# A change to a kernel

A Trainium2 kernel in raw Bass. Each change is traced through the code before it is run; then its result is given, and at the end why.

## The inputs

From the reference program:

~~~python
D_MODEL = 1024
BATCH = 1
SEQ = 512
DEPTH = 1
N_HEADS = 8
N_KV_HEADS = 2
HEAD_DIM = 64
GQA_GROUP = N_HEADS // N_KV_HEADS
ATTN_DIM = N_HEADS * HEAD_DIM
KV_DIM = N_KV_HEADS * HEAD_DIM
WINDOW = 128
ATTN_BLOCK = 128
ROT_DIM = HEAD_DIM // 4
ROPE_THETA = 500000.0
CONV_DIM = D_MODEL // 2
CONV_WIDTH = 3
SPLIT_SIZES = (ATTN_DIM, KV_DIM, KV_DIM, CONV_DIM, CONV_DIM, CONV_DIM, D_MODEL, D_MODEL)
PROJ_WIDTH = sum(SPLIT_SIZES)
SPLIT_POINTS = tuple(int(v) for v in np.cumsum(SPLIT_SIZES)[:-1])
N_GROUPS = 4
EXPERTS_PER_GROUP = 8
N_EXPERTS = N_GROUPS * EXPERTS_PER_GROUP
TOP_K = 2
D_FF_EXPERT = D_MODEL // 4
MOE_BLOCK = 128
NORM_EPS = 1e-6
MASK_VALUE = -1e30
DEPTH_2 = 2
GRID_W = 64
Q_BLOCK = 128
ROPE_THETA_2 = 10000.0
EPS = 1e-6
A_HEADS = 8
A_KV_HEADS = 2
B_HEADS = 8
B_Q_RANK = 384
B_KV_RANK = 256
B_NOPE = 64
B_ROPE = 32
B_V = 64
C_HEADS = 16
C_WIN_ROWS = 8
C_WIN_COLS = 16
D_FF = 4 * D_MODEL
A_Q = A_HEADS * HEAD_DIM
A_KV = A_KV_HEADS * HEAD_DIM
def setup_inputs(seed=0):
    out = dict(first_inputs(seed))
    for name, value in second_inputs(seed + 1).items():
        if name != "x":
            out[name + "_2"] = value
    return out
def setup_inputs(seed=0):
    import zlib
    import numpy as np
    out = dict(_drawn_inputs(seed))
    spreads = {}
    factors = {'q_norm_g': 7.567,
     'k_norm_g': 8.0,
     'attn_sink': 8.0,
     'b_router_group': 7.907,
     'b_router_expert': 5.142,
     'norm_mix_2': 4.155,
     'ev_a_q_norm_2': 8.0,
     'ev_a_k_norm_2': 8.0,
     'ev_b_q_norm_2': 8.0,
     'ev_b_kv_norm_2': 8.0,
     'od_rpb_2': 7.115}
    for name, (base, spread) in spreads.items():
        noise = np.random.default_rng([zlib.crc32(name.encode()), seed]).standard_normal(out[name].shape)
        drawn = base * np.exp(spread * noise) if base else spread * noise
        out[name] = __import__('jax').numpy.asarray(drawn.astype(out[name].dtype))
    for name, factor in factors.items():
        out[name] = (out[name] * factor).astype(out[name].dtype)
    return out
~~~

## The kernel

This version passes the check below. Parts that the changes do not touch are left out, as marked.

~~~python
from contextlib import ExitStack
import numpy as np
import concourse.bass as bass
from concourse import mybir
F = mybir.dt.float32
R = mybir.dt.float32r
I32 = mybir.dt.int32
U32 = mybir.dt.uint32
ALU = mybir.AluOpType
ACT = mybir.ActivationFunctionType
AX = mybir.AxisListType.X
T = 512
D = 1024
# ... lines 14 to 18 left out
NE = 32
NP = NE // 2
IN1, CONV, GATE, OUT1 = 0, 6, 18, 50
IN2, LOWC, ROT, UQ, UK, UV, EVO = 58, 64, 69, 70, 78, 82, 83
# ... lines 23 to 30 left out
def after(e, sem, n):
    if n > 0:
        e.wait_ge(sem, n)
class Steps:
    def __init__(self, sem):
        self.sem, self.n = sem, 0
    def add(self, instruction):
        self.n += 1
        instruction.then_inc(self.sem, 1)
class Heads:
    def __init__(self, pairs, unit0, pair0, kbs, scale, out_banks, sink=False, mask=None, sets=2, lag=2):
        self.pairs, self.unit0, self.pair0, self.kbs, self.sets = pairs, unit0, pair0, kbs, sets
        self.scale, self.out_banks, self.sink, self.mask = scale, out_banks, sink, mask
# ... lines 44 to 53 left out
def program(nc, A):
    ctx = ExitStack()
    with ctx:
        def sem(name):
            return ctx.enter_context(nc.semaphore(name))
        def at(name, shape, dt, kb):
            return nc.alloc_sbuf_tensor_at(name, shape, dt, offset=BASE + int(kb * KB))
        banks = ctx.enter_context(nc.psum_tensor("bank", [128, 8, 512], F))
        bank = [banks[:, i, :] for i in range(8)]
        X = at("X", [128, 8, T], F, 0)
        H = [at(f"H{i}", [128, 2, 8, T], R, 16 + 32 * i) for i in range(2)]
        raw = [at(f"raw{i}", [128, 1024], F, 80 + 4 * i) for i in range(6)]
        whi = [at(f"whi{i}", [128, 1024], R, k) for i, k in enumerate((104, 112, 116))]
        wlo = [at(f"wlo{i}", [128, 1024], R, k) for i, k in enumerate((108, 120, 124))]
# ... lines 68 to 76 left out
        keep = at("keep", [128, 96], F, 132.25)
        idx = at("idx", [128, 2, NP], U32, 132.75)
# ... lines 79 to 82 left out
        GO = at("GO", [128, 4, 32], F, 134.75)
        fl = at("fl", [128, 1], F, 135.25)
        fli = at("fli", [1, 1], I32, 135.375)
        tok = at("tok", [128, 8, 2], F, 135.5)
# ... lines 87 to 93 stand in the diff
        qF = at("qF", [128, 4, T], F, 144)
        kF = at("kF", [128, T], F, 152)
        vF = at("vF", [128, 4, 128], F, 154)
        ropeF = at("ropeF", [128, 2, T], F, 156)
# ... lines 98 to 102 left out
        H1 = H[1][:, :, :, :].rearrange("p a k t -> p (a k) t")
        PTF = [[at("PTF0", [128, 5, 256], F, 174), at("PTF1", [128, 5, 256], F, 187.5)],
               [at("PTF2", [128, 5, 256], F, 192.5), at("PTF3", [128, 5, 256], F, 197.5)]]
        PbF = [at(f"PbF{i}", [128, 384], F, k) for i, k in enumerate((138, 139.5, 141, 142.5, 156, 157.5))]
        M1 = at("M1", [128, 2, 8, T], R, 144)
# ... lines 108 to 110 left out
        GU = [at(f"GU{i}", [128, 8, 512], F, k) for i, k in enumerate((64, 144, 16, 32, 80, 176, 112))]
        DN = [at(f"DN{i}", [128, 2, 1024], F, k) for i, k in enumerate((48, 56, 96, 104, 192, 168))]
        lgs = at("lgs", [36, T], F, 200)
        rows = [at(f"rows{b}", [128, D], F, 160 + 4 * b) for b in range(4)]
        onehot = at("onehot", [128, 8, CAP], F, 200)
        M = at("M", [128, 8, 3, NE], F, 136)
        hb = [at(f"hb{i}", [128, D], F, k) for i, k in enumerate((140, 164))]
        hT = at("hT", [128, 8, 128], F, 160)
        yb = [at(f"yb{i}", [128, D], F, k) for i, k in enumerate((136, 200))]
        hid = at("hid", [128, 256], F, 133.5)
# ... lines 121 to 130 stand in the diff
        off = [202.0]
        def small(name, *shape):
            n = int(np.prod(shape))
# ... lines 134 to 152 left out
        CH = at("CH", [128, 2, 5, T], R, 182)
# ... lines 154 to 189 left out
        def turned(h, PT, b):
            lo, hi = h.kbs[b]
# ... lines 192 to 216 left out
        s_dn, s_hb, s_y = ([sem(f"s_{n}{i}") for i in range(k)] for n, k in (("dn", 6), ("hb", 2), ("y", 2)))
        s_gu = s_x[:7]
        s_hrow, s_out = sem("s_rows_stored"), sem("s_stored")
        s_yg = [sem(f"s_yg{b}") for b in range(4)]
        s_tabB, s_tabQ = sem("s_ropeB"), sem("s_turn")
        s_bia = [[sem(f"s_bia{hd}{part}") for part in range(3)] for hd in range(2)]
        s_hi, s_lo, s_tile, s_free = sem("split_hi"), sem("split_lo"), sem("tile_done"), sem("bank_freed")
# ... lines 224 to 233 left out
        s_lg, s_lgs, s_lt, s_rowt, s_rows = sem("logits"), sem("logits_out"), sem("logits_turned"), sem("rows_turned"), sem("rows_out")
        s_rt, s_rta, s_as, s_rk, s_map, s_slot, s_idx = sem("route_vec"), sem("route_act"), sem("chosen"), sem("ranks"), sem("maps"), sem("slot_sums"), sem("slot_tokens")
        s_fl, s_flp, s_flag = sem("over_sum"), sem("over_mm"), sem("over")
        s_zset = sem("zero_set")
# ... lines 238 to 244 stand in the diff
            sem("factor_ready"), sem("factor_col_mm"), sem("factor_col"), sem("k_copies"), sem("v_product"), sem("v_scaled"))
        s_relu, s_usq, s_uhi, s_ulo = sem("relu"), sem("relu_squared"), sem("u_hi"), sem("u_lo")
        own_act, own_vec = Steps(sem("act_step")), Steps(sem("vec_step"))
        def three(e, out, c, k, m, hi, lo, first, last, turned=False):
            wh = whi[c % 3][:, k * m:(k + 1) * m]
            wl = wlo[c % 3][:, k * m:(k + 1) * m]
            e.matmul(out, wh, hi, start=first, stop=False)
            e.matmul(out, wh, lo, start=False, stop=False)
            return e.matmul(out, wl, hi, start=False, stop=last)
        def product(e, c, n, tiles):
            e.wait_ge(s_lo, c + 1)
            count = len(tiles)
            for k, (hi, lo) in enumerate(tiles):
                last = three(e, bank[n][:, :], c, k, 128, hi, lo, k == 0, k == count - 1)
            last.then_inc(s_tile, 1)
        def products(e, cs, ns, tiles, k0, k1, ready, n0):
            for k in range(k0, k1):
                e.wait_ge(ready, n0 + k + 1)
                hi, lo = tiles[k]
                for c, n in zip(cs, ns):
                    if k == 0:
                        e.wait_ge(s_lo, c + 1)
                    last = three(e, bank[n][:, :], c, k, 128, hi, lo, k == 0, k == 7)
                    if k == 7:
                        last.then_inc(s_tile, 1)
        def slices(e, c, n, tiles, k0, k1):
            if k0 == 0:
                e.wait_ge(s_lo, c + 1)
            for k in range(k0, k1):
                hi, lo = tiles[k]
# ... lines 275 to 292 left out
        def heads_tensor(e, h, q, k, v, v_ready, ready, PT, Pb):
# ... lines 294 to 309 left out
            for t in range(h.end):
                if t < h.n:
                    pi, b = h.step(t)
                    lo, hi = h.kbs[b]
# ... lines 314 to 321 left out
                if u >= 0:
                    pi, b = h.step(u)
                    lo, hi = h.kbs[b]
# ... lines 325 to 338 left out
        def tensor_front(e):
# ... lines 340 to 412 left out
            for n in range(8):
                b, hf = n // 2, n % 2
# ... lines 415 to 426 left out
            slot_map(e, 2, 2, 3, 2 * NP).then_inc(s_slot, 1)
            e.wait_ge(s_fl, 1)
            e.matmul(bank[6][0:1, 0:1], fl[:, 0:1], ones[:, 0:1], start=True, stop=True).then_inc(s_flp, 1)
        def slot_map(e, n, a0, a1, c0):
            e.wait_ge(s_map, n)
            for i in range(8):
                for j in range(2):
                    last = e.matmul(bank[7][64 * j:64 * j + 64, c0:c0 + (a1 - a0) * NP], onehot[:, i, :],
                                    M[:, i, a0:a1, :].rearrange("p a (n j) -> p a n j", j=2)[:, :, :, j],
                                    start=i == 0, stop=i == 7, skip_group_check=True)
            return last
        def turn_rows_tensor(e, p):
            e.wait_ge(s_hb[p % 2], 16 * (p // 2 + 1))
            for hf in range(2):
                if p:
                    e.wait_ge(s_hTv, p)
                else:
                    e.wait_ge(s_rows, 8)
                for k in range(4):
                    i = 4 * hf + k
                    last = e.transpose(bank[hf][:, k * 128:(k + 1) * 128], hb[p % 2][:, i * 128:(i + 1) * 128], ident[:, :])
                last.then_inc(s_ht, 1)
        def tensor_experts(e):
            turn_rows_tensor(e, 0)
            for p in range(NP):
                out = bank[2 + p % 2]
                e.wait_ge(s_hTv, p + 1)
                for x in (2 * p, 2 * p + 1):
# ... lines 455 to 460 stand in the diff
                last.then_inc(s_up, 1)
                if p + 1 < NP:
                    turn_rows_tensor(e, p + 1)
                e.wait_ge(s_hid, p + 1)
                after(e, s_hidT, p)
                e.transpose(bank[4][:, 0:128], hid[:, 0:128], ident[:, :])
                e.transpose(bank[4][:, 128:256], hid[:, 128:256], ident[:, :]).then_inc(s_hidt, 1)
                e.wait_ge(s_hidT, p + 1)
                for x in (2 * p, 2 * p + 1):
                    e.wait_ge(s_dn[x % 6], 16 * (x // 6 + 1))
                for h2 in range(2):
                    after(e, s_yv if h2 else s_ya, p)
                    for k in range(2):
                        for j in range(2):
                            last = e.matmul(bank[5 + h2][64 * j:64 * j + 64, :], hidT[:, k, 64 * j:64 * j + 64],
# ... lines 476 to 498 stand in the diff
            for n in range(8):
                after(e, r_xg, n - 3)
                for k in range(4):
                    i = 4 * (n % 2) + k
                    last = e.transpose(ups[n % 4][:, k * 128:(k + 1) * 128], orow[n // 2][:, i * 128:(i + 1) * 128], ident[:, :])
                last.then_inc(r_xt, 1)
            e.wait_ge(r_xg, 8)
            for x in range(NE):
                s = x % 2
                e.wait_ge(r_dg, x + 1)
                after(e, r_hid, 2 * x)
                e.matmul(gate[:, :], ones[:, :], odg[:, :], start=True, stop=True).then_inc(r_gate, 1)
                e.wait_ge(r_w[s], 32 * (x // 2 + 1))
                for m in range(2):
                    for j in range(2):
                        after(e, r_took, 4 * (x - 1) + 2 * m + j + 1)
# ... lines 515 to 519 left out
                for i in range(8):
                    n = (8 * x + i) % 3
                    after(e, r_add, 8 * x + i - 2)
                    for k in range(2):
# ... lines 524 to 529 stand in the diff
            products(e, (58, 59, 60), (0, 1, 2), n3, 0, 8, s_hlo, 8)
            square_sum(e, 2)
            for i in range(5):
                if i:
# ... lines 534 to 553 left out
            for t in heads_tensor(
                    e, hA, lambda pi, hd, b: qA[64 * hd:64 * hd + 64, pi, b * 128:(b + 1) * 128],
                    lambda pi, hd, lo, hi: kA[64 * hd:64 * hd + 64, lo * 128:hi * 128],
# ... lines 557 to 596 left out
            for t in heads_tensor(
# ... lines 598 to 601 left out
                if t == 1:
                    e.wait_ge(s_lo, UV + 1)
                    for b, n in enumerate(UV_BANKS):
# ... lines 605 to 609 left out
                        for k in range(2):
                            hi, lo = (CH[:, a, 3 + k, b * 128:(b + 1) * 128] for a in range(2))
# ... lines 612 to 664 left out
        def project_tensor(e, c0, tiles, nxt, f0, n0):
            for i in range(2, 8):
                c = c0 + i
                if i == 2:
                    e.wait_ge(s_pta, 48 if c0 == EVO else 80)
                    e.wait_ge(s_ptv, 48 if c0 == EVO else 80)
# ... lines 671 to 673 left out
            e.wait_ge(s_free, freed(c0 + 5))
# ... lines 675 to 695 left out
        def split_hi(e, last):
            while act_split[0] <= min(last, END - 1):
                c = act_split[0]
                kt, m = chunks[c][1:]
                e.wait_ge(s_raw[c % 6], 16 * (c // 6 + 1))
                after(e, s_tile, c - 2)
                if c == IN2:
                    e.wait_ge(s_dnm, 2 * NP - 4)
                e.copy(whi[c % 3][:, 0:kt * m], raw[c % 6][:, 0:kt * m]).then_inc(s_hi, 1)
                act_split[0] += 1
        def scale_hi(e, n, i, Hn, gname):
            e.activation(Hn[:, 0, i, :], X[:, i, :], ACT.Identity, bias=0.0, scale=col(gname, i)).then_inc(s_hhi, 1)
# ... lines 708 to 714 left out
        def root(e, j, n, fine):
# ... lines 716 to 718 left out
            e.activation(rbc[:, :], rbc[:, :], ACT.Exp, scale=-0.5).then_inc(s_rexp if fine else s_rbc, 1)
# ... lines 720 to 724 left out
        def head_root(e, i, g, Z, fine):
# ... lines 726 to 729 left out
            e.activation(s[:, :], s[:, :], ACT.Exp, scale=-0.5).then_inc(s_hrt, 1)
# ... lines 731 to 733 left out
        def heads_scalar(e, h, PT, Pb, hi_out, view=None):
            def out(pi):
                src = bank[h.out_banks[pi % len(h.out_banks)]][:, :]
                e.wait_ge(s_pv, h.pair0 + pi + 1)
                e.copy(hi_out(pi), view(src) if view else src).then_inc(s_oh, 1)
            for t in range(h.end):
                if t < h.n:
                    pi, b = h.step(t)
                    lo, hi = h.kbs[b]
                    nk = (hi - lo) * 128
                    s = st[t % 4]
                    for hd in range(2):
# ... lines 746 to 750 left out
                        e.activation(pb[:, 0:nk], src[:, 0:nk], ACT.Exp, bias=s[:, hd:hd + 1],
                                     scale=-1.0 if h.mask else 1.0, accum_out=s[:, 2 + hd:3 + hd]).then_inc(s_ex, 1)
# ... lines 753 to 757 left out
                if u >= 0:
                    pi, b = h.step(u)
                    lo, hi = h.kbs[b]
# ... lines 761 to 770 left out
        def scalar_front(e):
# ... lines 772 to 787 left out
            def conv_mid(i):
                e.wait_ge(s_u, i + 1)
                e.activation(cf[3 * (i % 2) + 2][:, :], upad[i % 2][:, 1:T + 1], ACT.Identity, bias=col("cvb", i),
                             scale=col("cv1", i)).then_inc(s_cv1, 1)
            def conv_out(i):
                e.wait_ge(s_cv, i + 1)
                e.copy(conv_hi(i), cf[3 * (i % 2)][:, :]).then_inc(s_chi, 1)
# ... lines 795 to 806 left out
            for i in range(8):
# ... lines 808 to 814 left out
                e.copy(M1[:, 0, i, :], gm[4 * (i % 2) + 1][:, :]).then_inc(s_mhi, 1)
            e.preload_act_table_set("natural_log_exp_and_others")
            for i in range(8):
                split_hi(e, min(OUT1 + max(i + 2, 4), IN2 - 1))
# ... lines 819 to 821 left out
            own_act.add(e.activation(rc, bank[4][:, 0:4], ACT.Ln, bias=col("eps"), scale=1.0 / D))
            e.wait_ge(own_act.sem, own_act.n)
            e.activation(rc, rc, ACT.Exp, scale=-0.5).then_inc(s_rbc, 1)
            e.wait_ge(s_rbc, 2)
            e.wait_ge(s_tile, OUT1 + 8)
            for n in range(8):
                b, hf = n // 2, n % 2
                e.wait_ge(s_rowt, n + 1)
                e.activation(rows[b][:, hf * 512:(hf + 1) * 512], bank[n % 4][:, :], ACT.Copy, bias=0.0,
                             scale=rc[:, b:b + 1]).then_inc(s_rows, 1)
                if hf:
                    e.wait_ge(s_rows, n + 1)
                    e.dma_start(A["hrow"][b * 128:(b + 1) * 128, :], rows[b][:, :]).then_inc(s_hrow, 16)
            e.wait_ge(s_rt, 1)
            e.activation(gd[:, :, :], gd[:, :, :], ACT.Exp).then_inc(s_rta, 1)
            e.wait_ge(s_rt, 2)
# ... lines 838 to 853 stand in the diff
            e.preload_act_table_set("silu_and_others")
            for x in range(NE):
                for m in range(2):
# ... lines 857 to 859 left out
            e.wait_ge(r_add, 8 * NE)
        def scalar_back(e):
            for i in range(8):
                e.wait_ge(s_comb, i + 1)
                scale_hi(e, 8, i, H[0], "gm0")
            for i in range(8):
                square(e, 2, i)
            split_hi(e, 63)
            root(e, 2, 7, True)
            for i in range(5):
                e.wait_ge(s_free, 58 + i + 1)
                head_square(e, i, 5 + i, ZA)
                split_hi(e, min(61 + i + 2, END))
                head_root(e, i, 5 + i, ZA, True)
            def factor_in(i):
                src = bank[late_bank(LOWC + i)][:, :]
                e.wait_ge(s_tile, LOWC + i + 1)
                e.activation(CH[:, 0, i, :], src, ACT.Identity, bias=0.0, scale=col("bg", i)).then_inc(s_ch, 1)
# ... lines 878 to 887 left out
            for t in heads_scalar(e, hA, PTA, PbA, lambda i: H[1][:, 0, i, :]):
# ... lines 889 to 896 left out
                if t == 5:
                    for a, w in ((0, 384), (1, 256)):
# ... lines 899 to 901 left out
                        e.activation(fq[a][:, :], fq[a][:, :], ACT.Exp, scale=-0.5).then_inc(s_froot, 1)
# ... lines 903 to 909 left out
            for t in heads_scalar(e, hB, PTB, PbB, lambda i: H[1][:, 0, 4 + i, :]):
                if t == 1:
                    e.wait_ge(s_fcol, 1)
                    for b in range(4):
                        e.wait_ge(*((s_tile, UV + 1) if b == 3 else (s_uv, b + 1)))
                        e.activation(vB[:, b, :], bank[UV_BANKS[b]][:, :], ACT.Copy, bias=0.0,
                                     scale=fcol[:, b:b + 1]).then_inc(s_vb, 1)
# ... lines 917 to 933 left out
        def project_scalar(e, c0, j, Hn, gname):
            for i in range(8):
                split_hi(e, c0 + max(i + 2, 4))
                e.wait_ge(s_free, freed(c0 + i))
# ... lines 938 to 944 left out
        def ffn_scalar(e, f0, j, Hn, gname):
            root(e, j, 7, False)
            for q in range(4):
                for i in range(8):
# ... lines 949 to 959 left out
                    e.copy(U[:, 0, i, :], b[:, :]).then_inc(s_uhi, 1)
# ... lines 961 to 968 left out
        def split_lo(e, last):
            while vec_split[0] <= min(last, END - 1):
# ... lines 971 to 974 left out
                e.tensor_tensor(wlo[c % 3][:, 0:kt * m], raw[c % 6][:, 0:kt * m], h.bitcast(F),
                                ALU.subtract).then_inc(s_lo, 1)
                vec_split[0] += 1
        def scale_lo(e, n, i, Hn, gname):
            e.wait_ge(s_hhi, n + i + 1)
            e.scalar_tensor_tensor(Hn[:, 1, i, :], X[:, i, :], col(gname, i), Hn[:, 0, i, :].bitcast(F),
                                   ALU.mult, ALU.subtract).then_inc(s_hlo, 1)
# ... lines 982 to 986 left out
        def own(e, instruction):
            own_vec.add(instruction)
            e.wait_ge(own_vec.sem, own_vec.n)
# ... lines 990 to 993 left out
        def fine_root(e, k, n):
            e.wait_ge(s_rexp, 2 * k)
            newton(e, bank[n], D, acc, rbc, rbc).then_inc(s_rbc, 1)
# ... lines 997 to 1017 left out
        def heads_vector(e, h, PT, Pb, mask, mask_ready, lo_out, hi_in, view=None):
            def out(pi):
                src = bank[h.out_banks[pi % len(h.out_banks)]][:, :]
                e.wait_ge(s_oh, h.pair0 + pi + 1)
                e.tensor_tensor(lo_out(pi), view(src) if view else src, hi_in(pi).bitcast(F),
                                ALU.subtract).then_inc(s_ol, 1)
            for t in range(h.end):
                if t < h.n:
                    pi, b = h.step(t)
                    lo, hi = h.kbs[b]
# ... lines 1028 to 1060 left out
                if u >= 0:
                    pi, b = h.step(u)
                    lo, hi = h.kbs[b]
# ... lines 1064 to 1078 left out
        def vector_front(e):
# ... lines 1080 to 1122 left out
            def conv_rest(i):
                e.wait_ge(s_chi, i + 1)
                e.tensor_tensor(conv_lo(i), cf[3 * (i % 2)][:, :], conv_hi(i).bitcast(F), ALU.subtract).then_inc(s_clo, 1)
# ... lines 1126 to 1147 left out
            for i in range(8):
# ... lines 1149 to 1168 left out
                e.tensor_tensor(M1[:, 1, i, :], gb[:, :], M1[:, 0, i, :].bitcast(F), ALU.subtract).then_inc(s_mlo, 1)
# ... lines 1170 to 1193 left out
        def route(e):
# ... lines 1195 to 1211 left out
            e.tensor_tensor(gd[:, :, :], GL, gmx[:, :, :].to_broadcast([128, 4, 4]), ALU.subtract).then_inc(s_rt, 1)
            e.tensor_tensor(dd[:, :, :], m2[:, :, :], m1[:, :, :], ALU.subtract).then_inc(s_rt, 1)
# ... lines 1214 to 1221 left out
            e.tensor_tensor(onehot[:, :, :], io64[:, :].unsqueeze(1).to_broadcast([128, 8, CAP]),
                            rr[:, :, :].rearrange("p k t -> p (k t)").unsqueeze(2).to_broadcast([128, 8, CAP]),
                            ALU.is_equal).then_inc(s_map, 1)
            e.wait_ge(s_rta, 2)
            own_vec.add(e.tensor_reduce(gs[:, :, :], gd[:, :, :], AX, ALU.add))
            own(e, e.tensor_scalar(dn[:, :, :], ex[:, :, :], 1.0, None, ALU.add))
            own_vec.add(e.reciprocal(pg[:, :, :], gs[:, :, :]))
# ... lines 1229 to 1232 left out
            for j in range(2):
                last = e.tensor_scalar(idx[64 * j:64 * j + 64, :, :],
                                       bank[7][64 * j:64 * j + 64, 0:2 * NP].rearrange("p (a n) -> p a n", a=2), 4096.0, None,
                                       ALU.add)
                last.then_inc(s_idx, 1)
            e.tensor_tensor(M[:, :, 2, :], AK8, gt[:, :, :].rearrange("p k t -> p (k t)").unsqueeze(2)
                            .to_broadcast([128, 8, NE]), ALU.mult).then_inc(s_map, 1)
            own(e, e.tensor_scalar(ok[:, :, :], rr[:, :, :], float(CAP), None, ALU.is_lt))
            own_vec.add(e.tensor_tensor(gk[:, :, :], gt[:, :, :], ok[:, :, :], ALU.mult))
            own(e, e.tensor_scalar(flag[:, :].rearrange("p (k t) -> p k t", t=4), ok[:, :, :], -1.0, 1.0, ALU.mult, ALU.add))
            e.tensor_reduce(fl[:, :], flag[:, :], AX, ALU.add).then_inc(s_fl, 1)
            own(e, e.tensor_tensor(gov[:, :, :], gt[:, :, :], gk[:, :, :], ALU.subtract))
            own(e, e.tensor_tensor(GO[:, :, :], AK[:, 0, :, :], gov[:, 0, :].unsqueeze(2).to_broadcast([128, 4, 32]), ALU.mult))
            own(e, e.tensor_tensor(tmp[:, 0, :, :], AK[:, 1, :, :], gov[:, 1, :].unsqueeze(2).to_broadcast([128, 4, 32]),
# ... lines 1247 to 1253 stand in the diff
            e.wait_ge(s_flag, 1)
        def turn_rows_vector(e, p):
            e.wait_ge(s_ht, 2 * p + 2)
            if p:
                e.wait_ge(s_up, p)
            else:
                e.wait_ge(s_hrow, 64)
            e.tensor_tensor(hT[:, :, :], banks[:, 0:2, :].rearrange("p a (k q) -> p (a k) q", q=128),
                            g2.unsqueeze(2).to_broadcast([128, 8, 128]), ALU.mult).then_inc(s_hTv, 1)
        def vector_experts(e):
            turn_rows_vector(e, 0)
            for p in range(NP):
                e.wait_ge(s_silu, p + 1)
                e.tensor_tensor(hid[:, :], hid[:, :], bank[2 + p % 2][:, 256:512], ALU.mult).then_inc(s_hid, 1)
                if p + 1 < NP:
                    turn_rows_vector(e, p + 1)
# ... lines 1270 to 1294 stand in the diff
                b, hf = n // 2, n % 2
                e.wait_ge(r_xt, n + 1)
                e.tensor_tensor(XG[:, 4 * hf:4 * hf + 4, b * 128:(b + 1) * 128],
                                bank[1 + n % 4][:, :].rearrange("p (k q) -> p k q", q=128),
                                g2[:, 4 * hf:4 * hf + 4].unsqueeze(2).to_broadcast([128, 4, 128]), ALU.mult).then_inc(r_xg, 1)
# ... lines 1300 to 1302 left out
            for x in range(NE):
                after(e, r_gate, x)
# ... lines 1305 to 1307 left out
                for m in range(2):
# ... lines 1309 to 1311 left out
                    after(e, r_down, 8 * x)
# ... lines 1313 to 1320 left out
                for i in range(8):
                    e.wait_ge(r_down, 8 * x + i + 1)
                    after(e, r_add, 8 * x + i)
# ... lines 1324 to 1330 stand in the diff
            split_lo(e, 63)
            fine_root(e, 1, 7)
            e.wait_ge(s_rbc, 3)
# ... lines 1334 to 1342 left out
            def factor_take(i):
                c = LOWC + i
                e.wait_ge(s_ch, 2 * i + 2)
                e.scalar_tensor_tensor(CH[:, 1, i, :], bank[late_bank(c)][:, :], col("bg", i), CH[:, 0, i, :].bitcast(F),
                                       ALU.mult, ALU.subtract).then_inc(s_free, 1)
                if i not in (0, 3):
                    a = 0 if i < 3 else 1
                    after(e, s_fsum, 1 if i == 2 else 0)
# ... lines 1351 to 1369 left out
            for t in heads_vector(e, hA, PTA, PbA, None, None, lambda i: H[1][:, 1, i, :], lambda i: H[1][:, 0, i, :]):
# ... lines 1371 to 1400 left out
                if t == 9:
# ... lines 1402 to 1406 left out
                    e.wait_ge(own_vec.sem, own_vec.n)
# ... lines 1408 to 1414 left out
                if t == hA.end:
                    e.wait_ge(s_fc, 1)
                    e.tensor_copy(fcol, bank[1][:, 0:4]).then_inc(s_fcol, 1)
                    e.wait_ge(s_pv, 7)
                    e.wait_ge(s_frdy, 2)
                    for i in range(4):
                        e.wait_ge(s_tile, UK + i + 1)
                        for odd in range(2):
                            p0 = 64 * odd
                            last = e.tensor_tensor(kB[p0:p0 + 64, 2 * i + odd, :], bank[late_bank(UK + i)][p0:p0 + 64, :],
# ... lines 1425 to 1488 left out
        def ffn_vector(e, f0, j, Hn, gname, n):
            e.wait_ge(s_rbc, j + 1)
            for q in range(4):
                for i in range(8):
# ... lines 1493 to 1500 left out
                    e.tensor_tensor(U[:, 1, i, :], b[:, :], U[:, 0, i, :].bitcast(F), ALU.subtract).then_inc(s_ulo, 1)
# ... lines 1502 to 1512 left out
        def heads_pool(e, h, Pb):
            for t in range(h.n):
                lo, hi = h.kbs[h.step(t)[1]]
# ... lines 1516 to 1538 left out
        def gather(e, p):
            e.indirect_dma_start(
                out=hb[p % 2][:, :], out_offset=None, in_=A["hrow"],
                in_offset=bass.IndirectOffsetOnAxis(ap=idx[:, 0, p:p + 1], axis=0), bounds_check=T - 1,
                oob_is_err=False).then_inc(s_hb[p % 2], 16)
        def gpsimd_experts(e):
            e.wait_ge(s_zero, 128)
            for p in range(NP):
# ... lines 1547 to 1553 stand in the diff
                e.indirect_dma_start(
                    out=A["ybuf"], out_offset=bass.IndirectOffsetOnAxis(ap=idx[:, 1, p:p + 1], axis=0),
# ... lines 1556 to 1564 stand in the diff
                rotate_cos(e, i, 5 + i, ropeA[:, 0, :], ZA[2][i % 2], ZA[0][i % 2])
            for t in heads_pool(e, hA, PbA):
                if t == 5:
                    e.wait_ge(s_tabB, 32)
# ... lines 1569 to 1572 left out
        chunks = [(A["w1_in"][i], 8, 128) for i in range(6)]
        chunks += [(A["w1_conv"][i], 8, 128) for i in range(12)]
        for i in range(8):
            chunks += [(A["w1_ga"][i], 8, 128), (A["w1_gc"][i], 8, 128), (A["w1_cp"][i], 4, 128), (A["w1_ap"][i], 4, 128)]
        chunks += [(A["w1_out"][i], 8, 128) for i in range(8)]
        chunks += [(A["w2_in"][i], 8, 128) for i in range(6)] + [(A["w2_c"][i], 8, 128) for i in range(5)]
        chunks += [(A["w2_kr"][0], 8, 128)] + [(A["w2_uq"][i], 3, 128) for i in range(8)]
        chunks += [(A["w2_uk"][i], 2, 128) for i in range(4)] + [(A["w2_uv"], 2, 512)]
        chunks += [(A["w2_evo"][i], 8, 128) for i in range(8)]
        for l in range(2):
            if l:
                chunks += [(A["w2_qkv"][i], 8, 128) for i in range(24)] + [(A["w2_odo"][i], 8, 128) for i in range(8)]
            for q in range(4):
                chunks += [(A[f"w_up{l}"][8 * q + i], 8, 128) for i in range(8)]
                chunks += [(A[f"w_down{l}"][8 * q + i], 8, 128) for i in range(8)]
        xT = A["xT"].rearrange("p (k t) -> p k t", t=T)
        sent = [0]
        def load(e, last):
            while sent[0] <= min(last, END - 1):
                c = sent[0]
                ap, kt, m = chunks[c]
                if c < IN2 or c >= IN2 + 6:
                    after(e, s_lo, c - 5)
                elif c == IN2:
                    e.wait_ge(s_dnm, 2 * NP - 4)
                e.dma_start(raw[c % 6][:, 0:kt * m], ap).then_inc(s_raw[c % 6], 16)
# ... lines 1599 to 1604 stand in the diff
            e.dma_start(vec[:], A["vec"]).then_inc(s_vec, 16)
            for i in range(8):
                e.dma_start(X[:, i, :], xT[:, i, :]).then_inc(s_x[i], 16)
                if i % 3 == 0:
                    load(e, i // 3)
            for tile, name in consts:
                src = A[name]
# ... lines 1612 to 1617 left out
            e.dma_start(ropeF[:, :, :], A["c_ropeF"].rearrange("p (a t) -> p a t", a=2)).then_inc(s_tab, 16)
            e.dma_start(maskF[:, :], A["c_maskF"]).then_inc(s_tab, 16)
            load(e, 15)
            e.wait_ge(s_zset, 1)
            for i in range(8):
                if i % 2 == 0 and i:
                    load(e, 3 * (i // 2) + 12)
                e.dma_start(A["ybuf"][i * 128:(i + 1) * 128, :], zero[:, :]).then_inc(s_zero, 16)
# ... lines 1626 to 1628 left out
            load(e, IN2 - 1)
# ... lines 1630 to 1637 left out
            e.wait_ge(s_lo, IN2 - 4)
            load_dn(e, 2)
            e.wait_ge(s_lo, IN2)
            load_gu(e, 4)
            e.wait_ge(s_tile, IN2 - 1)
            load_gu(e, 6)
            e.wait_ge(s_tile, IN2)
            load_gu(e, 1)
            e.wait_ge(s_hb[0], 16)
# ... lines 1647 to 1672 stand in the diff
            e.dma_start(bia[hd][:, c0:c1], A["c_bias"][2 * pi + hd][:, c0:c1]).then_inc(s_bia[hd][part], 16)
        def sync_rest(e):
            e.wait_ge(s_up, NP)
            e.wait_ge(s_dnm, 2 * NP)
            for b in range(4):
                e.dma_start(orow[b][:, :], A["hrow"][b * 128:(b + 1) * 128, :]).then_inc(r_h, 16)
# ... lines 1679 to 1684 stand in the diff
        def sync_back(e):
            e.wait_ge(s_comb, 8)
            e.dma_start(ropeA[:, :, :], A["c_ropeA"].rearrange("p (a t) -> p a t", a=2)).then_inc(s_tab, 16)
            load(e, LOWC + 10)
            e.wait_ge(s_rope, 10)
            for i in range(2):
                e.dma_start(ropeB[i][:, :], A["c_ropeB"][:, i * T:(i + 1) * T]).then_inc(s_tabB, 16)
                e.dma_start(turnQ[i][:, :], A["c_turnQ"][i]).then_inc(s_tabQ, 16)
# ... lines 1693 to 1704 left out
            for i in range(8):
                e.wait_ge(s_fin, i + 1)
                e.dma_start(A["outT"][:, i * T:(i + 1) * T], X[:, i, :]).then_inc(s_out, 16)
            e.wait_ge(s_out, 128)
        s_fin = sem("final")
        r_dg, r_gate, r_took, r_mm, r_hid, r_silu, r_down, r_add, r_own = (
            sem(f"rest_{n}") for n in ("diag", "gate", "taken", "product", "hid", "silu", "down", "added", "step"))
        r_w = [sem(f"rest_w{i}") for i in range(2)]
        r_h, r_xt, r_xg = (sem(f"rest_{n}") for n in ("rows", "rows_turned", "rows_out"))
# ... lines 1714 to 1741 left out
def tables():
# ... lines 1743 to 1754 left out
    place = np.arange(128)[:, None, None, None] + 128 * np.arange(4)[None, None, :, None] - 4096
# ... lines 1756 to 1853 left out
    for base, nb, first, lo in ((0, 2, 0, 0), (256, 3, 1, 0), (640, 2, 3, 2)):
# ... lines 1855 to 1886 left out
def kernel(**inputs):
# ... lines 1888 to 1891 left out
    A = {}
    for name, a in arrays.items():
        A[name] = nc.dram_tensor("in_" + name, a.shape, mybir.dt.from_np(a.dtype), kind="ExternalInput").ap()
    A["hrow"] = nc.dram_tensor("hrow", (T, D), F, kind="Internal").ap()
    A["ybuf"] = nc.dram_tensor("ybuf", (2 * T, D), F, kind="Internal").ap()
    A["outT"] = nc.dram_tensor("outT", (128, 8 * T), F, kind="ExternalOutput").ap()
# ... lines 1898 to 1901 left out
~~~

## The check

Each version is built for the chip and then run in the instruction-level simulator with its race detector on. The run must end, and the outputs must be finite and agree with the reference within bounds. A version can fail by a data race, a semaphore race, a deadlock, NaN or inf, wrong values, a read of memory that it has not written, or a refusal by the build. The simulator fills memory that was never written with NaN and refuses most reads of bytes that still belong to an earlier tile. The race detector takes semaphore waits and drains, with what follows from them, as order. Queue order serves between TensorE's matmuls and transposes, except in the row-tile case below; on another engine it does not order a compute instruction's write after an earlier compute instruction's read, whatever the distance. It also counts as data races, when nothing orders them, two engines on one PSUM bank and 32-partition quadrant, reads included; two matmuls from different row tiles of one tiling mode into one bank and quadrant; and two Pool instructions in which different Q7 cores both read or both write the same 16 partitions, the cores being counted from each operand's start partition. A wait on an engine's compute instruction covers its earlier compute instructions. Most reads of SBUF or PSUM bytes last written under another tensor's name are refused, padding included.

## Change 1, to the kernel above

~~~diff
--- before.py
+++ after.py
@@ -87,7 +87,7 @@
         rbc = at("rbc", [128, T], F, 136)
         acc = at("acc", [128, T], F, 138)
         tm = [at(f"tm{i}", [128, T], F, 140 + 2 * i) for i in range(2)]
-        rc, fcol, gslot, tslot = keep[:, 0:4], keep[:, 16:20], keep[:, 24:40], keep[:, 40:41]
+        rc, fcol, gslot, tslot = keep[:, 0:4], keep[:, 16:20], keep[:, 24:40], keep[:, 40:42]
         consts = ((ident, "c_ident"), (ones, "c_ones"), (bones, "c_bones"), (permF, "c_permF"),
                   (permA, "c_permA"), (permB, "c_permB"), (triu, "c_triu"),
                   (io64, "c_io64"), (tok, "c_tok"), (bro, "b_router"), (wr, "w_router"))
@@ -121,10 +121,12 @@
         hidT = at("hidT", [128, 2, 128], F, 204)
         YG = [[at(f"YG{k}{b}", [128, D], F, n + 4 * b) for b in range(4)] for k, n in enumerate((144, 64))]
         place = at("place", [128, T], F, 205)
-        pick = at("pick", [128, T], F, 194)
+        pick = [at(f"pick{q}", [128, T], R, 192 + 2 * q) for q in range(2)]
+        yhi, ylo = ([at(f"y{n}{q}", [128, D], R, k) for q, k in enumerate(ks)]
+                    for n, ks in (("hi", (168, 164)), ("lo", (172, 160))))
         oGU = [at(f"oGU{i}", [128, 8, 512], F, 16 + 16 * i) for i in range(2)]
         oDN = [at(f"oDN{i}", [128, 2, 1024], F, 48 + 8 * i) for i in range(2)]
-        orow = [at(f"orow{b}", [128, D], F, 160 + 4 * b) for b in range(4)]
+        orow = [at(f"orow{b}", [128, D], F, 32 + 4 * b) for b in range(4)]
         odg = at("odg", [128, T], F, 204)
         oa = [at(f"oa{i}", [128, T], F, k) for i, k in enumerate((196, 198))]
         ob = [at(f"ob{i}", [128, T], F, k) for i, k in enumerate((140, 142))]
@@ -238,7 +240,9 @@
         s_ht, s_hTv = sem("h_turned"), sem("hT_scaled")
         s_up, s_silu, s_hid, s_hidt, s_hidT, s_dnm = sem("up_done"), sem("silu"), sem("hid"), sem("hid_turned"), sem("hidT"), sem("down_done")
         s_ya, s_yv = sem("y_act"), sem("y_vec")
-        s_weven, s_wodd, s_yt, s_comb = sem("y_sum_even"), sem("y_sum_odd"), sem("y_turned"), sem("combined")
+        s_wp, s_wv, s_yt, s_comb = sem("y_sum_pool"), sem("y_sum_vec"), sem("y_added"), sem("combined")
+        s_yhi, s_ylo = sem("y_hi"), sem("y_lo")
+        s_guh = sem("gu_second_halves")
         s_br = sem("left_over_done")
         s_ch, s_fsum, s_fac, s_fmean, s_froot, s_frdy, s_fc, s_fcol, s_kc, s_uv, s_vb = (
             sem("factor_hi"), sem("factor_added"), sem("factor_sum"), sem("factor_mean"), sem("factor_root"),
@@ -455,6 +459,8 @@
                     e.wait_ge(s_gu[x % 7], 16 * (x // 7 + 2))
                 after(e, s_hid, p - 1)
                 for k in range(8):
+                    if p == NP - 1 and k == 4:
+                        e.wait_ge(s_guh, 32)
                     for j in range(2):
                         last = e.matmul(out[64 * j:64 * j + 64, :], hT[:, k, 64 * j:64 * j + 64],
                                         GU[(2 * p + j) % 7][:, k, :], start=k == 0, stop=k == 7)
@@ -476,23 +482,27 @@
                                             DN[(2 * p + j) % 6][:, k, h2 * 512:(h2 + 1) * 512], start=k == 0, stop=k == 1)
                     last.then_inc(s_dnm, 1)
         def tensor_combine(e):
-            for b in range(4):
-                for i in range(8):
-                    if i % 4 == 0:
-                        e.wait_ge(s_wodd if i else s_weven, b + 1)
-                    if b == i == 0:
-                        e.wait_ge(s_hTv, NP)
-                        e.wait_ge(s_hid, NP)
-                    if b == 0 and i == 4:
-                        e.wait_ge(s_hidT, NP)
-                        e.wait_ge(s_ya, NP)
-                        e.wait_ge(s_yv, NP)
+            for b, hf in ((0, 0), (1, 0), (0, 1), (1, 1), (2, 0), (2, 1), (3, 0), (3, 1)):
+                e.wait_ge(s_wp if b < 3 else s_wv, 2 * (b % 3) + hf + 1)
+                if b == 0:
+                    e.wait_ge(s_hTv, NP)
+                    e.wait_ge(s_hid, NP)
+                    e.wait_ge(s_hidT, NP)
+                if b == 0 and hf:
+                    e.wait_ge(s_ya, NP)
+                    e.wait_ge(s_yv, NP)
+                for i in range(4 * hf, 4 * hf + 4):
                     e.matmul(bank[i][:, b * 128:(b + 1) * 128], YG[0][b][:, i * 128:(i + 1) * 128], ident[:, :],
                              start=b == 0, stop=False, is_transpose=True, skip_group_check=True)
-            e.wait_ge(s_map, 3)
-            for i in range(8):
-                e.matmul(bank[i][:, :], yb[(NP - 1) % 2][:, i * 128:(i + 1) * 128], pick[:, :], start=False, stop=True,
-                         skip_group_check=True).then_inc(s_yt, 1)
+            e.wait_ge(s_map, 4)
+            e.wait_ge(s_ylo, 4)
+            for i in range(8):
+                for q in range(2):
+                    e.matmul(bank[i][:, :], yhi[q][:, i * 128:(i + 1) * 128], pick[q][:, :], start=False, stop=False,
+                             skip_group_check=True)
+                    last = e.matmul(bank[i][:, :], ylo[q][:, i * 128:(i + 1) * 128], pick[q][:, :], start=False, stop=q == 1,
+                                    skip_group_check=True)
+                last.then_inc(s_yt, 1)
         def tensor_rest(e):
             gate, ups, outs = bank[0], bank[1:5], bank[5:8]
             e.wait_ge(r_h, 64)
@@ -524,6 +534,7 @@
                         last = e.matmul(outs[n][:, :], oDN[s][:, k, i * 128:(i + 1) * 128], oa[k][:, :],
                                         start=k == 0, stop=k == 1)
                     last.then_inc(r_down, 1)
+            e.wait_ge(r_add, 8 * NE)
         def tensor_back(e):
             n3 = n_tiles(H[0])
             e.wait_ge(s_comb, 3)
@@ -838,16 +849,33 @@
             e.activation(ex[:, :, :], dd[:, :, :], ACT.Exp).then_inc(s_rta, 1)
         def scalar_experts(e):
             e.preload_act_table_set("silu_and_others")
+            def rows_out(p, hf):
+                return e.activation(yb[p % 2][:, hf * 512:(hf + 1) * 512], bank[5 + hf][:, :], ACT.Copy, bias=0.0,
+                                    scale=gslot[:, p:p + 1])
+            def high(q, hf):
+                e.copy(yhi[q][:, hf * 512:(hf + 1) * 512], yb[q][:, hf * 512:(hf + 1) * 512]).then_inc(s_yhi, 1)
             for p in range(NP):
                 e.wait_ge(s_up, p + 1)
                 after(e, s_hidt, p)
                 e.activation(hid[:, :], bank[2 + p % 2][:, 0:256], ACT.Silu).then_inc(s_silu, 1)
+                if p == NP - 1:
+                    split_hi(e, IN2 + 1)
                 e.wait_ge(s_dnm, 2 * p + 1)
                 after(e, s_y[p % 2], 16 * (p // 2))
                 if p == 0:
                     e.wait_ge(s_flag, 1)
-                e.activation(yb[p % 2][:, 0:512], bank[5][:, :], ACT.Copy, bias=0.0,
-                             scale=gslot[:, p:p + 1]).then_inc(s_ya, 1)
+                rows_out(p, 0).then_inc(s_ya, 1)
+                if p == NP - 2:
+                    e.wait_ge(s_ya, p + 1)
+                    e.wait_ge(s_yv, p + 1)
+                    high(0, 0)
+                    high(0, 1)
+            e.wait_ge(s_ya, NP)
+            high(1, 0)
+            e.wait_ge(s_dnm, 2 * NP)
+            rows_out(NP - 1, 1).then_inc(s_yv, 1)
+            e.wait_ge(s_yv, NP)
+            high(1, 1)
             split_hi(e, IN2 + 2)
             e.preload_act_table_set("natural_log_exp_and_others")
         def scalar_rest(e):
@@ -1247,7 +1275,7 @@
                                    ALU.mult))
             own(e, e.tensor_tensor(GO[:, :, :], GO[:, :, :], tmp[:, 0, :, :], ALU.add))
             e.wait_ge(s_slot, 2)
-            own_vec.add(e.tensor_copy(tslot, bank[7][:, NP - 1:NP]))
+            own_vec.add(e.tensor_copy(tslot, bank[7][:, NP - 2:NP]))
             own(e, e.tensor_copy(gslot, bank[7][:, 2 * NP:3 * NP]))
             e.wait_ge(s_flp, 1)
             e.tensor_copy(fli[:, :], bank[6][0:1, 0:1]).then_inc(s_flag, 1)
@@ -1270,25 +1298,27 @@
                 e.wait_ge(s_hidt, p + 1)
                 after(e, s_dnm, 2 * p)
                 e.tensor_copy(hidT[:, :, :], bank[4][:, 0:256].rearrange("p (k q) -> p k q", q=128)).then_inc(s_hidT, 1)
-                if p == NP - 1:
+                if p < NP - 1:
+                    e.wait_ge(s_dnm, 2 * p + 2)
+                    after(e, s_y[p % 2], 16 * (p // 2))
+                    e.tensor_scalar(yb[p % 2][:, 512:1024], bank[6][:, :], gslot[:, p:p + 1], None, ALU.mult).then_inc(s_yv, 1)
+                if p >= NP - 2:
+                    q = p - NP + 2
                     e.wait_ge(s_tab, 48)
-                    e.tensor_scalar(pick[:, :], place[:, :], tslot, None, ALU.is_equal).then_inc(s_map, 1)
-                e.wait_ge(s_dnm, 2 * p + 2)
-                after(e, s_y[p % 2], 16 * (p // 2))
-                e.tensor_scalar(yb[p % 2][:, 512:1024], bank[6][:, :], gslot[:, p:p + 1], None, ALU.mult).then_inc(s_yv, 1)
+                    e.tensor_scalar(pick[q][:, :], place[:, :], tslot[:, q:q + 1], None, ALU.is_equal).then_inc(s_map, 1)
         def add_both(e, b, hf):
             y0, y1 = (YG[k][b][:, hf * 512:(hf + 1) * 512] for k in range(2))
             return e.tensor_tensor(y0, y0, y1, ALU.add)
         def vector_combine(e):
-            for b in range(4):
-                e.wait_ge(s_yg[b], 32)
-                add_both(e, b, 0).then_inc(s_weven, 1)
+            e.wait_ge(s_yg[3], 32)
+            for hf in range(2):
+                add_both(e, 3, hf).then_inc(s_wv, 1)
             split_lo(e, IN2 + 2)
             for i in range(8):
                 e.wait_ge(s_yt, i + 1)
                 e.tensor_tensor(X[:, i, :], X[:, i, :], bank[i][:, :], ALU.add).then_inc(s_comb, 1)
-                if i >= 3:
-                    scale_lo(e, 8, i - 3, H[0], "gm0")
+                if i >= 2:
+                    scale_lo(e, 8, i - 2, H[0], "gm0")
         def vector_rest(e):
             mine = Steps(r_own)
             for n in range(8):
@@ -1324,7 +1354,7 @@
                     e.tensor_tensor(X[:, i, :], X[:, i, :], bank[5 + (8 * x + i) % 3][:, :], ALU.add).then_inc(r_add, 1)
             e.wait_ge(r_add, 8 * NE)
         def vector_back(e):
-            for i in range(5, 8):
+            for i in range(6, 8):
                 scale_lo(e, 8, i, H[0], "gm0")
             for i in range(8):
                 add_square(e, 2, i)
@@ -1547,7 +1577,7 @@
                 if p + 2 < NP:
                     e.wait_ge(s_ht, 2 * p + 2)
                     gather(e, p + 2)
-                if p + 1 == NP:
+                if p + 2 >= NP:
                     continue
                 e.wait_ge(s_ya, p + 1)
                 e.wait_ge(s_yv, p + 1)
@@ -1556,9 +1586,19 @@
                     in_=yb[p % 2][:, :], in_offset=None, bounds_check=2 * T - 1, oob_is_err=False).then_inc(s_y[p % 2], 16)
             e.wait_ge(s_flag, 1)
         def gpsimd_combine(e):
-            for b in range(4):
+            def low(q, hf):
+                c0, c1 = 512 * hf, 512 * hf + 512
+                e.wait_ge(s_yhi, 2 * q + hf + 1)
+                e.tensor_tensor(ylo[q][:, c0:c1], yb[q][:, c0:c1], yhi[q][:, c0:c1].bitcast(F),
+                                ALU.subtract).then_inc(s_ylo, 1)
+            low(0, 0)
+            low(0, 1)
+            for b in range(3):
                 e.wait_ge(s_yg[b], 32)
-                add_both(e, b, 1).then_inc(s_wodd, 1)
+                for hf in range(2):
+                    add_both(e, b, hf).then_inc(s_wp, 1)
+            low(1, 0)
+            low(1, 1)
         def gpsimd_back(e):
             e.wait_ge(s_tab, 64)
             for i in range(5):
@@ -1599,6 +1639,9 @@
                 sent[0] += 1
         def load_gu(e, x):
             e.dma_start(GU[x % 7][:, :, :], A["w_gu"][x].rearrange("p (k n) -> p k n", n=512)).then_inc(s_gu[x % 7], 16)
+        def load_half(e, x, hf, landed):
+            e.dma_start(GU[x % 7][:, 4 * hf:4 * hf + 4, :],
+                        A["w_gu"][x].rearrange("p (k n) -> p k n", n=512)[:, 4 * hf:4 * hf + 4, :]).then_inc(landed, 16)
         def load_dn(e, x):
             e.dma_start(DN[x % 6][:, :, :], A["w_dn"][x].rearrange("p (k n) -> p k n", n=1024)).then_inc(s_dn[x % 6], 16)
         def sync_front(e):
@@ -1647,26 +1690,33 @@
             load_dn(e, 3)
             load_dn(e, 5)
         def sync_experts(e):
-            for p in range(NP):
-                if p + 1 == NP:
-                    continue
+            x0, x1 = NE - 2, NE - 1
+            for p in range(NP - 2):
                 e.wait_ge(s_up, p + 1)
                 for x in (2 * p + 7, 2 * p + 8):
-                    if x < NE:
+                    if x < x0:
                         load_gu(e, x)
+                if p == NP - 4:
+                    load_half(e, x1, 0, s_gu[x1 % 7])
+                    load_half(e, x0, 1, s_guh)
+                    load_half(e, x1, 1, s_guh)
                 e.wait_ge(s_dnm, 2 * p + 2)
                 for x in (2 * p + 6, 2 * p + 7):
                     if x < NE:
                         load_dn(e, x)
+                if p == NP - 5:
+                    load_half(e, x0, 0, s_gu[x0 % 7])
                 if p == 1:
                     e.dma_start(place[:, :], A["c_place"]).then_inc(s_tab, 16)
                 if p == NP - 3:
                     load(e, IN2 + 2)
+            e.wait_ge(s_up, NP - 1)
             for i in range(2):
-                e.wait_ge(s_y[i], 16 * ((NP - i) // 2))
+                e.wait_ge(s_y[i], 16 * ((NP - 2) // 2))
             for b in range(4):
                 for k in range(2):
                     e.dma_start(YG[k][b][:, :], A["ybuf"][k * T + b * 128:k * T + (b + 1) * 128, :]).then_inc(s_yg[b], 16)
+            e.wait_ge(s_yg[3], 32)
             load(e, IN2 + 5)
         def load_bias(e, pi, hd, part):
             c0, c1 = ((0, 256), (256, 640), (640, 896))[part]
@@ -1679,6 +1729,8 @@
             for x in range(NE):
                 s = x % 2
                 after(e, r_down, 8 * (x - 1))
+                if x == 1:
+                    e.wait_ge(r_xg, 8)
                 e.dma_start(oGU[s][:, :, :], A["w_gu"][x].rearrange("p (k n) -> p k n", n=512)).then_inc(r_w[s], 16)
                 e.dma_start(oDN[s][:, :, :], A["w_dn"][x].rearrange("p (k n) -> p k n", n=1024)).then_inc(r_w[s], 16)
             e.wait_ge(r_add, 8 * NE)
~~~

### Trace

1. The diff in order.
- `tslot` grows to `keep[:, 40:42]`.
- `pick` becomes two float32r tiles at 192 and 194 KB. New `yhi` sits at 168 and 164, new `ylo` at 172 and 160. `orow` moves from 160 to 32.
- Semaphores `s_wp`, `s_wv`, `s_yhi`, `s_ylo`, `s_guh` replace `s_weven` and `s_wodd`.
- PE waits `s_guh` 32 at pair 15, k 4. `tensor_combine` is reordered and adds split matmuls. `tensor_rest` ends with a wait on `r_add`.
- ACT takes bank 6 of pair 15 and writes `yhi`. Vector makes `pick` for pairs 14 and 15, and adds only YG block 3.
- Pool drops the scatter of pair 14, writes `ylo` and adds blocks 0 to 2.
- Sync splits the loads of experts 30 and 31 into halves, reads YG earlier, and guards oGU[1] by `r_xg`.

2. Is `tslot` the right column pair? `bank[7][:, NP-2:NP]` is columns 14 and 15, the token slots (a=0). Column q=0 goes with pair 14, held in `yb[0]`; q=1 goes with pair 15, held in `yb[1]`. The copy precedes `own(...gslot)`, whose wait covers it. Whether keep column 41 has another user is in left-out lines.

3. Pick bytes 192–196 lie in DN slot 4 (192–200). Its last expert is x=28, used in pair 14. Vector at p=14 first executes `wait_ge(s_dnm, 30)`, the end of both halves of that down product, then writes `pick[0]`; `pick[1]` follows at p=15. `s_tab` reaches 48 with ropeF, maskF and place; ropeA comes only after `s_comb` 8. `s_map` counts onehot 1, M 2, picks 3 and 4, and PE waits for 4.

4. Could `yhi[0]`/`ylo[0]` (168–176) hit DN slot 5, x=29? ACT at p=14 waits `s_ya` 15 and `s_yv` 15. Vector's fifteenth `s_yv` comes after `s_dnm` 30, so the reads of x=29 are finished. No later expert reloads that slot. Pool's `low(0,0)` follows `s_yhi` 1, so it inherits the order.

5. `yhi[1]` (164–168) covers `hb[1]`, read by PE transposes of pair 15. `ylo[1]` (160–164) covers hT, read by the up product of pair 15. ACT writes after its pair-15 `rows_out`, itself after `s_dnm` 31. A wait on PE covers its earlier instructions, so both readers are done. Pool writes `ylo[1]` after `s_yhi` 3.

6. Can two engines incrementing `s_yv` confuse a wait? Vector gives 1 to 15. ACT gives 16 after having itself waited `s_yv` 15. No wait for 15 can be met by ACT's increment in place of Vector's. Bank 6 is read by ACT after `s_dnm` 32; PE touches banks 4–7 in combine only after `s_ya` and `s_yv` 16. `yb[1]` was last read by scatter 13; ACT's wait `16 * (15 // 2)` = 112 is seven odd scatters, pairs 1 to 13.

7. Expert halves. x=30 uses GU slot 2, last held by x=23 (pair 11); its first half loads at p=11 after `s_up` 12. x=31 uses slot 3, last x=24 (pair 12); its first half and both second halves load at p=12 after `s_up` 13. Tensor's wait for x=30 is 16*(4+2)=96: the X load plus x=2, 9, 16, 23 and 30 give six increments of 16. k 0–3 read only first halves. `s_guh` 32 is the full total of its two DMAs, so the Trainium skill's warning on SBUF loads sharing one semaphore ("DMA: Bandwidth & Descriptors") does not bite. x=29 is still loaded by the full call at p=11, and DN 30 and 31 at p=12.

8. YG targets: YG0 at 144–160 overlays GU slot 1 (x=29), YG1 at 64–80 overlays slot 0 (x=28). Both are used in pair 14; sync waits `s_up` 15. `s_y[i]` 112 is scatters 0..12 and 1..13, seven each. Rows of pairs 14 and 15 in ybuf stay zero from the zero DMAs, and their values come through `pick`, so nothing is counted twice.

9. Does any wait cycle? At p=14 ACT waits Vector's `s_yv` 15, which needs the down product of pair 14, not Silu of pair 15. Early `split_hi(IN2+1)` at p=15 needs raw 58 and 59, sent at sync p=13 after `s_dnm` 28. Targets whi[1] and whi[2] (112–120) are in GU slot 6, x=27, pair 13, already done. Pool's `low(0,*)` needs `s_yhi` 2, from p=14. YG adds need sync only. No cycle appears.

10. Combine by hand: (0,0) waits `s_wp` 1, (1,0) waits 3, (0,1) waits 2, (1,1) waits 4, (2,*) wait 5 and 6, (3,*) wait `s_wv` 1 and 2. Pool issues 1 to 6 in that block order. In each bank b=0 comes first with start, and b=1..3 land on disjoint columns whose bits are clear. The skill's PSUM page says an fp32 transpose sets the bits, so the later matmuls without start add. Banks 0,1 are released by `s_hTv`, 2,3 by `s_hid`, 4 by `s_hidT`, and 5,6 by `s_ya`/`s_yv`; bank 7 was read by Vector long before.

11. Values: `yhi[q]` plus `ylo[q]` times a 0/1 `pick[q]` gives the rows to nearly fp32. Empty slots hold 0, while place stays within −4096..−3585, so none match. All R operands are written as R by ACT, Pool or Vector, and all lie in SBUF, legal for Pool.

12. Reuse afterwards: `acc` and `rbc` (136–140) overlay `yb[0]`, now read by ACT and Pool. ACT rewrites them after `s_comb`, which follows `s_yt`, which follows PE's `s_ylo` 4, which follows Pool and ACT. Vector's `scale_lo` runs i−2 = 0..5, then 6 and 7 in back, eight in all. PE reuses banks 0–2 only after `s_comb` 3.

13. Rest branch: orow at 32–48 loads after `s_up` 16, oGU[1] waits `r_xg` 8, oGU[0] is at 16–32. The old combine got its bank order from Vector's sums; now blocks 0–2 come from Pool, and the added `r_add` wait restores that order. XG's address is in left-out lines.

14. Weighing: no fault follows from the printed lines. The riskiest access is ACT's write of `yhi[0]` over DN slot 5 while pair 15 runs; `e.wait_ge(s_yv, p + 1)` closes it. Remaining risk lies in keep column 41 and the unseen tiles. The forecast is a pass.

Verdict before the run: it passes the check (chance of passing: 86 in 100).

### Result

The version passed the check. It also gave the right result on a Trainium2 chip.

## Why change 1 passed

A near version failed with a data race:

~~~text
RaceCondition: Single-core race (core 0)
READ(yb0_153) without proper synchronization with prior op WRITE(yb0_153) which is Activation instruction #245, but this READ is only synchronized with Activation instructions through #244.
Prior Instruction I-4526 : ACT Activation wait:S[s_y0]>=112 out=[dt.float32@yb0_153_set:[[1024, 128], [1, 512]]] in=[dt.float32@bank_set+2560:[[4096, 128], [1, 512]], 0, dt.float32@keep_76_set+38:[[96, 128], [1, 1]], 0] func=ActivationFunctionType.Copy  update:S[y_act]++1
Current Instruction I-4528 : ACT TensorCopy wait:S[y_vec]>=15 out=[dt.float32r@yhi0_168_set:[[1024, 128], [1, 512]]] in=[dt.float32@yb0_153_set:[[1024, 128], [1, 512]]]  update:S[y_hi]++1
~~~

From that version to this one:

~~~diff
--- before.py
+++ after.py
@@ -867,4 +867,5 @@
                 rows_out(p, 0).then_inc(s_ya, 1)
                 if p == NP - 2:
+                    e.wait_ge(s_ya, p + 1)
                     e.wait_ge(s_yv, p + 1)
                     high(0, 0)
~~~

The easiest place to break is ACT's own read-after-write on `yb`. At p = 14 `rows_out(p, 0)` writes `yb[0][:, 0:512]`, and `high(0, 0)` soon reads the same half on the same engine. `e.wait_ge(s_ya, p + 1)` asks for 15, the increment of that very write.

The near version lacked only this line. Its message names the pair: I-4526 (#245) writes `yb0_153` and updates `y_act`; I-4528 reads it after only `y_vec` >= 15. Vector's fifteenth `s_yv` follows the down product of pair 14 and so ACT's earlier Silu, likely #244, but not the row write. It protects the other half, `yb[0][:, 512:1024]`, and the DN slot 5 bytes under `yhi[0]`.

Pair 15 has the same guard: `e.wait_ge(s_ya, NP)` before `high(1, 0)`, `e.wait_ge(s_yv, NP)` before `high(1, 1)`.

The rule is that queue order on ACT does not make a write visible to a later read; a semaphore wait that covers the write, or an explicit drain, must stand between them. The check's text gives queue order only to TensorE, and the message applies the rule. The Trainium skill's VectorE page reports a stale same-engine read on trn2, including a ScalarE accumulator output used as the next scale. The near version on a chip: not run.

The trace in hindsight. The forecast was right. None of the steps fails. Steps 3 to 6 carry most of it: recounted, `s_dnm` 30 frees DN slots 4 and 5, seven scatters per parity give 112, and ACT waits 15 before it makes increment 16 of `s_yv`.

The reasons are incomplete. Step 4 lists "`s_ya` 15 and `s_yv` 15" but uses them only for the overlay. No step asks whether ACT's copy may read what ACT has just written, and step 14 credits `s_yv` with the riskiest access, the wait that the near version also had.

Step 2 leaves column 41 of `keep` open, and step 13 leaves XG's address open; step 13 also takes the order of the rest and combine parts from unprinted calls. The pass shows no column 41 clash on the run path.

To carry over. When a change makes ACT read a buffer half that ACT wrote shortly before, look for a wait on that write's own semaphore value; a wait on Vector's counter may cover only the earlier ACT instructions on which Vector depended.
